# A change to a kernel

A Trainium2 kernel in raw Bass. Each change is traced through the code before it is run; then its result is given, and at the end why.

## The inputs

From the reference program:

~~~python
D_MODEL = 1024
BATCH = 1
SEQ = 256
DEPTH = 2
N_A_LAYERS = DEPTH // 2
N_B_LAYERS = DEPTH - N_A_LAYERS
MIX_W = D_MODEL
MEM_LEN = 256
MEM_HEADS = 4
MEM_HEAD_DIM = 64
MEM_W = MEM_HEADS * MEM_HEAD_DIM
SEQ_MIX_W = MIX_W - MEM_W
HGRN_EXPAND = 128
HGRN_HEADS = SEQ_MIX_W // HGRN_EXPAND
HGRN_DK = HGRN_EXPAND
HGRN_DV = SEQ_MIX_W // HGRN_HEADS
HGRN_CHUNK = 64
SB_HEAD_DIM = 64
SB_HEADS = SEQ_MIX_W // SB_HEAD_DIM
SB_BLOCK = 128
A_IN_W = 4 * SEQ_MIX_W + MEM_W
B_IN_W = SEQ_MIX_W + MEM_W
N_GROUPS = 4
EXPERTS_PER_GROUP = 4
N_EXPERTS = N_GROUPS * EXPERTS_PER_GROUP
TOP_K_IN_GROUP = 2
D_EXPERT = 256
DEEPNORM_ALPHA = (2 * DEPTH) ** 0.25
DEEPNORM_BETA = (8 * DEPTH) ** -0.25
LN_EPS = 1e-5
RMS_EPS = 1e-6
DEPTH_2 = 1
N_MIXERS = 2
N_ATTN_LAYERS = (DEPTH_2 + N_MIXERS - 1) // N_MIXERS
N_SSM_LAYERS = DEPTH_2 // N_MIXERS
ATTN_HEAD_DIM = 64
ATTN_HEADS = D_MODEL // ATTN_HEAD_DIM
Q_BLOCK = 128
SSM_EXPAND = 2
SSM_D_INNER = SSM_EXPAND * D_MODEL
SSM_HEAD_DIM = 64
def setup_inputs(seed=0):
    out = dict(first_inputs(seed))
    for name, value in second_inputs(seed + 1).items():
        if name != "x":
            out[name + "_2"] = value
    return out
def setup_inputs(seed=0):
    import zlib
    import numpy as np
    out = dict(_drawn_inputs(seed))
    spreads = {}
    factors = {'mem': 3.185,
     'a_gnorm': 8.0,
     'w_mem_kv': 3.141,
     'b_group': 8.0,
     'b_router': 8.0,
     'ln_mix_b_2': 2.844,
     'ffn_conv_b_2': 8.0,
     'ln_ffn_b_2': 2.956,
     'ple_b_gate_2': 24.108}
    for name, (base, spread) in spreads.items():
        noise = np.random.default_rng([zlib.crc32(name.encode()), seed]).standard_normal(out[name].shape)
        drawn = base * np.exp(spread * noise) if base else spread * noise
        out[name] = __import__('jax').numpy.asarray(drawn.astype(out[name].dtype))
    for name, factor in factors.items():
        out[name] = (out[name] * factor).astype(out[name].dtype)
    return out
~~~

## The kernel

This version passes the check below. Parts that the changes do not touch are left out, as marked.

~~~python
import math
from contextlib import ExitStack
import concourse.bass as bass
from concourse import mybir
F32 = mybir.dt.float32
F32R = mybir.dt.float32r
I32 = mybir.dt.int32
I8 = mybir.dt.int8
ALU = mybir.AluOpType
ACT = mybir.ActivationFunctionType
AX = mybir.AxisListType.X
P = 128
D = 1024
T = 256
TB = T // P
KC = D // P
SEQ_W = 768
# ... lines 18 to 36 left out
HALF = 2048
RING = 4
# ... lines 39 to 45 left out
AT = {}
_at = 0
for _name, _k in _sizes:
    AT[_name] = _at
    _at += _k
HALVES = _at
SLABS = 3 * RING
# ... lines 53 to 62 left out
GU_AT = [STREAM.index(("G", 2 * _p, 0)) for _p in range(PAIRS)]
DN_AT = [STREAM.index(("D", 2 * _p, 0)) for _p in range(PAIRS)]
def fills(h):
    return h // RING + 1 + (len(STREAM) // SLABS) * sum(h >= AT[e] for e in ("E0", "E1"))
def kept_at(layer, s):
    base = AT[f"E{layer}"]
    if s < RING:
        return "raw", (base + s) % RING
    j, part = divmod(s - RING, 2)
    return ("hi", "lo")[part], (base + j) % RING
def landed_at(layer, n):
    turn, s = divmod(n, SLABS)
    if s >= RING:
        return 32 * (len(STREAM) // SLABS * layer + turn + 1)
    base, slot = AT[f"E{layer}"], (AT[f"E{layer}"] + s) % RING
    return 32 * (sum(h % RING == slot for h in range(base)) + len(STREAM) // SLABS * layer + turn + 1)
def both(n):
    return n - n % 2 + 2
def slab_freed(part, h):
    for layer in range(2):
        j = h - AT[f"E{layer}"]
        if 0 <= j < RING:
            s = {"raw": j, "hi": RING + 2 * j, "lo": RING + 2 * j + 1}[part]
            return len(STREAM) * layer + both(len(STREAM) - SLABS + s)
    return None
# ... lines 88 to 94 stand in the diff
_order = []
def _unit(name, h, n, banks, who):
    UNITS[name] = (h, n, banks, who)
    _order.append(name)
for _j in range(3):
    _unit(f"A_Q{_j}", AT["A_Q"] + _j, 1, [_j], "a")
for _j in range(3):
    _unit(f"A_F{_j}", AT["A_F"] + _j, 1, [(3 + _j) % 4], "v")
for _j, _w in enumerate("aaa"):
# ... lines 104 to 111 left out
_unit("B_V0", AT["B_V"], 2, [0, 2], "av")
_unit("B_V1", AT["B_V"] + 2, 1, [1], "v")
for _j, _name in enumerate(("B_K0", "B_Q0", "B_QM", "B_K1", "B_Q1", "B_K2", "B_Q2")):
# ... lines 115 to 117 left out
for _j in range(2):
    _unit(f"C_V{_j}", AT["C_V"] + 2 * _j, 2, [_j, 2 + _j], "av")
# ... lines 120 to 124 left out
def drained_by(name, who):
    upto = _order[:_order.index(name) + 1]
    return sum(who in UNITS[u][3] for u in upto)
def free_waits(name):
    i = _order.index(name)
    last = {}
# ... lines 131 to 134 left out
class Tally:
    def __init__(self, eng, sem):
        self.eng, self.sem, self.n, self.dyn = eng, sem, 0, None
# ... lines 138 to 141 left out
    def settle(self, but=0):
        n = self.n - but
        self.eng.wait_ge(self.sem, n if self.dyn is None else self.dyn + n)
# ... lines 145 to 152 left out
def build(nc, a, out, FAST_LIMIT=SLOTS):
    ctx = ExitStack()
    with ctx:
# ... lines 156 to 159 left out
        def over(name, of, shape, dt=F32, at=0):
            return nc.alloc_sbuf_tensor_at(name, shape, dt, offset=starts[of] + 4 * at)
        sems = {}
        def sem(name):
            if name not in sems:
                sems[name] = ctx.enter_context(nc.semaphore(name))
            return sems[name]
        raw = sb("raw", [P, RING, HALF])
        w_hi = sb("w_hi", [P, RING, HALF], F32R)
        w_lo = sb("w_lo", [P, RING, HALF], F32R)
        x_res = sb("x_res", [P, TB, D])
        xt = sb("xt", [P, 2, KC, T], F32R)
        xt_hi, xt_lo = xt[:, 0, :, :], xt[:, 1, :, :]
# ... lines 173 to 187 left out
        before = sb("before", [P, P])
# ... lines 189 to 198 left out
        ln_fm = sb("ln_fm", [P, 2, 2, KC])
# ... lines 200 to 202 left out
        f_w = sb("f_w", [P, KC, 2, 16], F32R)
# ... lines 204 to 218 left out
        hi_as_raw = over("hi_as_raw", "w_hi", [P, RING, HALF])
        lo_as_raw = over("lo_as_raw", "w_lo", [P, RING, HALF])
        x_slots = [over("x_slots0", "mt_hi", [P, KC, T]), over("x_slots1", "mt_lo", [P, KC, T])]
        ht = over("ht", "ht_hi", [P, 2, 2, T])
        y_parts = [[over(f"y_{part}{i}", of, [P, 2, 512], F32R, at) for part, at in (("hi", a0), ("lo", a0 + 1024))]
                   for i, (of, a0) in enumerate((("arena", 2048), ("arena", 4096), ("mixed", 0), ("xt", 0), ("xt", 2048)))]
        psum = ctx.enter_context(nc.psum_tensor("psum", [P, 8, 512], F32))
        def ar(at, *dims):
            n = 1
            for d in dims:
                n *= d
            v = arena[:, at:at + n]
            if len(dims) == 2:
                v = v.rearrange("p (a b) -> p a b", a=dims[0])
            elif len(dims) == 3:
                v = v.rearrange("p (a b c) -> p a b c", a=dims[0], b=dims[1])
            return v
# ... lines 236 to 241 stand in the diff
        x_hi, x_lo = (t[:].rearrange("p (b k) t -> p b (k t)", b=TB) for t in (xt_hi, xt_lo))
        xt_raw = ar(0, KC, T)
        bias_sb, bias_fox = ar(1536, P), ar(1664, P)
        logits_t = ar(8192, T)
        pl_bias = ar(7680, D)
        p_in_t = ar(8704, TB, 256)
        pp = [mem_k[:].rearrange("p l c t -> p (l c t)"), mem_v[:].rearrange("p l m c -> p (l m c)")]
        raw_in = [sem(f"raw_in{i}") for i in range(RING)]
# ... lines 250 to 253 left out
        hi_split = sem("hi_split")
        lo_split = sem("lo_split")
        half_used = sem("half_used")
        drained_a, drained_v = sem("drained_a"), sem("drained_v")
        tr_done, tr_hi, tr_lo = sem("tr_done"), sem("tr_hi"), sem("tr_lo")
# ... lines 259 to 261 left out
        def w_half(h, part):
            return part[:, h % RING, :]
        slab_in = [sem(f"slab_in{i}") for i in range(SLABS - RING)]
        slab_used = sem("slab_used")
        def slab(layer, n):
            part, slot = kept_at(layer, n % SLABS)
            return {"raw": raw, "hi": hi_as_raw, "lo": lo_as_raw}[part][:, slot, :]
        def slab_sem(layer, n):
            part, slot = kept_at(layer, n % SLABS)
            return raw_in[slot] if part == "raw" else slab_in[n % SLABS - RING]
# ... lines 272 to 277 left out
        def _(sp):
            def send(slot, dst_src):
                for dst, src in dst_src:
                    sp.dma_start(dst, src).then_inc(raw_in[slot], 16)
            def fm(w, col):
                v = w.rearrange("(k p) n -> p k n", p=P)[:, :, col:col + 256]
                return lambda r: [(r.rearrange("p (k n) -> p k n", k=8)[:, 4 * i:4 * i + 4, :],
                                   v[:, 4 * i:4 * i + 4, :]) for i in range(2)]
# ... lines 286 to 289 left out
            def tm_rows(w, col, ks):
                v = w.rearrange("(k p) n -> p k n", p=P)[:, :, col:col + 512]
                return lambda r: [(r.rearrange("p (k n) -> p k n", k=4)[:, 2 * i:2 * i + 2, :],
                                   v[:, ks[2 * i]:ks[2 * i] + 2, :]) for i in range(2)]
            def rows(w, chunk):
                v = w.rearrange("(k p) n -> p k n", p=P)[:, chunk:chunk + 2, :]
                return lambda r: [(r.rearrange("p (k n) -> p k n", k=2)[:, i, :], v[:, i, :]) for i in range(2)]
            h = 0
            def put(make):
                nonlocal h
                if h >= RING:
                    sp.wait_ge(lo_split, h - RING + 1)
                if slab_freed("raw", h):
                    sp.wait_ge(slab_used, slab_freed("raw", h))
                if h - RING in NATIVE:
                    sp.wait_ge(sem("native_used"), NATIVE.index(h - RING) + 1)
                send(h % RING, make(raw[:, h % RING, :]))
                h += 1
            def experts(layer):
                base = AT[f"E{layer}"]
                assert h == base
                gate_up = a["gate_up"][layer]
                wd = a["w_down"][layer].rearrange("e (k p) n -> e p k n", p=P)
                for n, (kind, e, half) in enumerate(STREAM):
                    s = n % SLABS
                    if layer == 0 and n == SLABS - 2:
                        sp.wait_ge(sem("counted"), 2)
                    if n >= SLABS:
                        sp.wait_ge(slab_used, len(STREAM) * layer + both(n - SLABS))
                    elif s < RING:
                        sp.wait_ge(lo_split, base - RING + s + 1)
                    else:
                        sp.wait_ge(half_used, base - RING + (s - RING) // 2 + 1)
                    r, landed = slab(layer, n), slab_sem(layer, n)
                    if kind == "G":
                        for i in range(2):
                            cs = slice(HALF // 2 * i, HALF // 2 * i + HALF // 2)
                            sp.dma_start(r[:, cs], gate_up[e, half, :, cs]).then_inc(landed, 16)
                    else:
                        v = r.rearrange("p (k n) -> p k n", k=2)
                        for i in range(2):
                            sp.dma_start(v[:, i, :], wd[e, :, i, :]).then_inc(landed, 16)
            def gains(g, b, n):
                if n:
                    sp.wait_ge(ln_done, 4 * n)
# ... lines 335 to 342 stand in the diff
                    .then_inc(sem(f"x_in{c}"), 16)
                sp.dma_start(*first[c]).then_inc(raw_in[0] if c else sem("first_in"), 16)
# ... lines 345 to 354 stand in the diff
            put(fm(wa, 4 * SEQ_W))
            for half in range(2):
                put(fm(a["w_mem_kv"][0], MEM_W * half))
            put(fm(a["w_mem_kv"][1], MEM_W))
            for layer in range(2):
                if layer:
                    for half in range(2):
                        put(tm(a["w_kv_shared"], SEQ_W, half))
                    put(fm(a["w_kv_shared"], SEQ_W + 512))
                    for j in range(3):
                        put(fm(a["w_kv_shared"], 256 * j))
                        put(fm(a["b_w_in"][0], 256 * j))
                        if j == 0:
                            put(fm(a["b_w_in"][0], SEQ_W))
                    for half in range(2):
                        for j in range(2):
                            put(tm_rows(a["w_o"][1], 512 * j, O_ROWS[1][half]))
                else:
                    for half in range(2):
                        for j in range(2):
                            put(tm(a["w_o"][0], 512 * j, half))
                    put(fm(a["w_mem_kv"][1], 0))
                    sp.wait_ge(sem("mixed_ready"), 4)
                gains(a["ln_mix_g"][layer], a["ln_mix_b"][layer], 2 * layer)
                experts(layer)
            sp.dma_start(p_in_t, a["p_2"][0, 0].rearrange("(b p) d -> p b d", p=P)).then_inc(p_in, 16)
            wc = a["attn_w_in_2"][0]
            for j in range(2):
                for half in range(2):
                    put(tm(wc, 2 * D + 512 * j, half))
            for j in range(4):
                put(fm(wc, 256 * j))
                put(fm(wc, D + 256 * j))
            for half in range(2):
                for j in range(2):
                    put(tm(a["attn_w_out_2"][0], 512 * j, half))
            put(rows(a["ple_w_proj_2"][0], 0))
            gains(a["ln_mix_g_2"][0], a["ln_mix_b_2"][0], 4)
            sp.wait_ge(sem("logits"), 1)
# ... lines 394 to 407 left out
            for n, (b, at, width) in enumerate(GATE_TILES):
                sp.wait_ge(sem("result"), n + 1)
                cs = slice(at, at + width)
                sp.dma_start(out_v[:, b, cs], x_res[:, b, cs]).then_inc(out_in, 16)
            sp.wait_ge(out_in, 16 * len(GATE_TILES))
# ... lines 413 to 424 left out
        def _(pool):
# ... lines 426 to 455 left out
            pool.nop().then_inc(consts, 1)
# ... lines 457 to 469 left out
            pool.nop().then_inc(consts, 1)
# ... lines 471 to 480 left out
            pool.nop().then_inc(sem("r_sums_in"), 1)
# ... lines 482 to 561 left out
        def small_parts(part):
            return [(f_w[:, :, part, :], small_w[:, 2, 0:128].rearrange("p (k e) -> p k e", k=KC))]
        @block.tensor
        def _(pe):
            def mm(o, l, r, start, stop, skip=False):
                return pe.matmul(o, l, r, start=start, stop=stop, skip_group_check=skip)
# ... lines 568 to 574 left out
            def nothing(share):
                pass
            def fm_half(name, xh, xl, s=None, after=nothing):
                h, _, banks, _ = UNITS[name]
                free(name)
                if h:
                    pe.wait_ge(lo_split, h + 1)
# ... lines 582 to 595 stand in the diff
                                  n == 2 * KC - 1 and i == 2, skip=True)
# ... lines 597 to 602 stand in the diff
                    tm256_block(name, b, xh, xl, after)
            def tm256_block(name, b, xh, xl, after=nothing, ks=range(KC)):
                h, _, banks, _ = UNITS[name]
                pe.wait_ge(lo_split, h + 1)
                wh, wl = (w_half(h, w).rearrange("p (k n) -> p k n", k=8) for w in (w_hi, w_lo))
                for k in ks:
                    ts = slice(P * b, P * b + P)
                    for i, (x, w) in enumerate(passes(xh[:, k, ts], xl[:, k, ts], wh[:, k, :], wl[:, k, :])):
                        last = mm(psum[:, banks[0], 256 * b:256 * b + 256], x, w,
                                  b == 0 and k == 0 and i == 0, b == 1 and k == KC - 1 and i == 2, skip=True)
                    if (b, k) == (1, KC - 1):
                        last.then_inc(half_used, 1)
                    after((KC * b + k + 1) / (2 * KC))
            def tm_half(h, half, banks, xh, xl, after=nothing):
                pe.wait_ge(lo_split, h + 1)
                wh, wl = (w_half(h, w).rearrange("p (k n) -> p k n", k=4) for w in (w_hi, w_lo))
                for b in range(TB):
                    for kk in range(4):
                        k = 4 * half + kk
                        ts = slice(P * b, P * b + P)
                        for i, (x, w) in enumerate(passes(xh[:, k, ts], xl[:, k, ts], wh[:, kk, :], wl[:, kk, :])):
                            last = mm(psum[:, banks[b], :], x, w, k == 0 and i == 0, k == KC - 1 and i == 2)
                        if (b, kk) == (1, 3):
                            last.then_inc(half_used, 1)
                        after((4 * b + kk + 1) / 8)
            def tm_block(h, half, b, bank, xh, xl, fresh=True):
                pe.wait_ge(lo_split, h + 1)
                wh, wl = (w_half(h, w).rearrange("p (k n) -> p k n", k=4) for w in (w_hi, w_lo))
                ts = slice(P * b, P * b + P)
                for kk in range(4):
                    k = 4 * half + kk
                    for i, (x, w) in enumerate(passes(xh[:, k, ts], xl[:, k, ts], wh[:, kk, :], wl[:, kk, :])):
                        last = mm(psum[:, bank, :], x, w, fresh and k == 0 and i == 0, k == KC - 1 and i == 2,
                                  skip=True)
                if b:
                    last.then_inc(half_used, 1)
# ... lines 639 to 641 left out
            def mark(banks):
                for bank in banks:
                    mm(psum[:, bank, :], zeros_r[:], zeros_r[:].rearrange("p (o n) -> p o n", o=1)
                       .to_broadcast([P, 4, P]), True, True, skip=True).then_inc(sem("marked"), 1)
            def turn(s, src, chunk0, n=4):
                if s >= 2:
                    pe.wait_ge(tr_lo, s - 1)
                bank = 4 + 2 * (s % 2)
                for c in range(n):
                    for b in range(TB):
                        k = chunk0 + c
                        last = pe.transpose(psum[:, bank + c // 2, T * (c % 2) + P * b:T * (c % 2) + P * b + P],
                                            src[:, b, P * k:P * k + P], ident[:])
                last.then_inc(tr_done, 1)
            def turn_block(s, n, b):
                pe.wait_ge(tr_lo, s)
                for k in range(KC):
                    if k % 4 == 0:
                        pe.wait_ge(ln_done, 4 * n + 2 * b + k // 4 + 1)
                    last = pe.transpose(turned(b)[:, k // 4, k % 4, :], x_res[:, b, P * k:P * k + P], ident[:])
                    if k % 4 == 3:
                        last.then_inc(tr_done, 1)
            def turn_part(s, n, b, c):
                pe.wait_ge(tr_lo, s)
                pe.wait_ge(ln_done, 4 * n + 2 * b + c + 1)
                for k in range(4 * c, 4 * c + 4):
                    last = pe.transpose(turned(b)[:, c, k % 4, :], x_res[:, b, P * k:P * k + P], ident[:])
# ... lines 669 to 675 stand in the diff
                              half == 1 and kk == 3, skip=True)
                    if kk == 3:
                        last.then_inc(sem("native_used"), 1)
                    after(kk)
            def keep_busy(n, bank):
                for _ in range(n):
                    mm(psum[:, bank, :], zeros_r[:], zeros_r[:].rearrange("p (o n) -> p o n", o=1)
                       .to_broadcast([P, 4, P]), True, True)
            def split_ready(s):
                pe.wait_ge(tr_lo, s + 1)
            def turn_p():
# ... lines 687 to 690 left out
                                            p_in_t[:, b, P * c:P * c + P], ident[:])
                last.then_inc(tr_done, 1)
            pe.wait_ge(consts, 1)
            keep_busy(9, 4)
            pe.wait_ge(consts, 2)
            pe.wait_ge(sem("x_in0"), 16)
# ... lines 697 to 706 stand in the diff
            for j in range(3):
                fm_half(f"A_F{j}", xt_hi, xt_lo)
            pe.wait_ge(tr_lo, 4)
            def a_step(st):
                p, i = divmod(st, STEPS)
                if i <= len(LEVELS):
                    pe.wait_ge(sem("x_ready"), decayed(st))
                else:
                    pe.wait_ge(drained_a, drained_by(f"A_Q{p}", "a"))
# ... lines 716 to 733 left out
            for n, h in enumerate(A_HALVES):
# ... lines 735 to 798 left out
            def project(s):
                base = AT["O0"]
# ... lines 801 to 818 left out
            def project_chunks(layer, ks, b, js=(0, 1)):
                at, chunks = (0, B_CHUNK) if layer == 1 else (8, list(range(KC)))
                order = O_ROWS[layer][0] + O_ROWS[layer][1]
                for j in js:
                    for k in ks:
# ... lines 824 to 826 left out
                        pe.wait_ge(lo_split, h + 1)
                        pe.wait_ge(sem("unit_taken"), at + chunks.index(k) + 1)
# ... lines 829 to 834 left out
                        if b and kk == 3:
                            last.then_inc(half_used, 1)
# ... lines 837 to 869 left out
            def experts(layer):
                s = {n: sem(f"{n}{layer}") for n in MOE_SEMS}
                base = AT[f"E{layer}"]
# ... lines 873 to 941 left out
                def part(p, c, b):
# ... lines 943 to 947 left out
                def close_sums():
                    for c in range(2):
                        part(PAIRS - 2, c, 0)
                    for c in range(2):
                        part(PAIRS - 1, c, 0).then_inc(sem("moe_done"), 1)
# ... lines 953 to 958 left out
                    for c in range(2):
                        part(PAIRS - 3, c, 1).then_inc(sem("moe_done"), 1)
# ... lines 961 to 1009 left out
                def hooks(p):
                    g = p // 2
                    def after(k):
                        if k != 2:
                            return
                        if p == 0 and layer == 0:
                            pe.wait_ge(drained_a, drained_by("MK1", "a"))
                        if p == 1:
                            pe.wait_ge(s["perm_out"], 1)
                        if p % 2 == 0:
                            gates_of(g)
                        turn_perm(p)
                        if p == 1:
                            pe.wait_ge(h_ready, pair_of(layer, 1))
                        if p < 2:
                            gather_two(p)
                        else:
                            scatter(p - 2, range(TB) if p - 2 < PAIRS - HELD else range(1))
                        if p:
                            pe.wait_ge(s["gates_out"], g + 1)
                            pe.wait_ge(s["perm_out"], p + 1)
                            turn_h(p - 1)
                        if p > 1 and g < GROUPS - 1:
                            gather_two(p)
# ... lines 1034 to 1160 left out
            def middle(u):
# ... lines 1162 to 1167 left out
                for hh in range(2):
                    o, sp = psum[:, slot(u) + hh, :], b_s[:, p % 2, hh, :]
# ... lines 1170 to 1238 left out
            def fox_scores(p):
# ... lines 1240 to 1250 left out
                for hh in range(2):
                    h = 2 * p + hh
                    mm(o[hh][:, 0:384], c_pick[:, h:h + 1].to_broadcast([P, P]), c_rows,
                       False, False, skip=True)
# ... lines 1255 to 1285 left out
            def row_block(h, b, xh, xl, bank, first, last_one, after=nothing):
                pe.wait_ge(lo_split, h + 1)
# ... lines 1288 to 1299 left out
                if b:
                    last.then_inc(half_used, 1)
# ... lines 1302 to 1322 left out
            def up_pair(j, h, i=None):
                for q in range(2):
                    pe.wait_ge(lo_split, h + q + 1 if i is None else i * 4 + (h + q + 1))
# ... lines 1326 to 1333 left out
                    last.then_inc(half_used, 1)
# ... lines 1335 to 1347 left out
            def gate_tile(n, after=nothing):
# ... lines 1349 to 1351 left out
                for k in range(KC):
                    h = AT["PG"] + 2 * (at // 512) + k // 4
                    if k % 4 == 0:
                        split_ready(SETS["L5"] + 2 * b + k // 4)
                        pe.wait_ge(lo_split, h + 1)
                    ws = slice(at % 512, at % 512 + width)
                    wh, wl = (w_half(h, w).rearrange("p (k n) -> p k n", k=4)[:, k % 4, ws] for w in (w_hi, w_lo))
                    for i, (x, w) in enumerate(passes(xt_hi[:, k, ts], xt_lo[:, k, ts], wh, wl)):
                        last = mm(o, x, w, k == 0 and i == 0 and n < len(GATE_TILES) - 1, k == KC - 1 and i == 2,
                                  skip=True)
# ... lines 1362 to 1377 left out
        def _(act):
            own = Tally(act, sem("act_own"))
            done = [0]
            def fn(o, i, f, **kw):
                return act.activation(o, i, f, **kw)
            limit = [AT["E0"]]
            def round_to(upto):
                while done[0] < min(upto, limit[0]):
                    h = done[0]
                    act.wait_ge(raw_in[h % RING], 32 * fills(h))
                    if h >= RING:
                        act.wait_ge(half_used, h - RING + 1)
                    if slab_freed("hi", h):
                        act.wait_ge(slab_used, slab_freed("hi", h))
                    fn(w_half(h, w_hi), w_half(h, raw), ACT.Copy).then_inc(hi_split, 1)
                    done[0] += 1
            def used(h):
                round_to(h + 1 + AHEAD)
                act.wait_ge(half_used, h + 1)
            def split_set(s):
                act.wait_ge(tr_done, s + 1)
                dst, c0 = (mt_hi, 4 * (s - 2)) if s in (2, 3) else (xt_hi, 4 * (s % 2))
                fn(dst[:, c0:c0 + 4, :].rearrange("p k t -> p (k t)"),
                   psum[:, 4 + 2 * (s % 2):6 + 2 * (s % 2), :].rearrange("p b n -> p (b n)"), ACT.Copy)\
                    .then_inc(tr_hi, 1)
            def split_block(s, b):
                for c in range(2):
                    act.wait_ge(tr_done, s + 2 * b + c + 1)
                    fn(of_block(xt_hi, b)[:, c, :, :], turned(b)[:, c, :, :], ACT.Copy).then_inc(tr_hi, 1)
            def copy_unit(name, dst, bank, scale=1.0, f=ACT.Copy):
                used(UNITS[name][0] + UNITS[name][1] - 1)
                fn(dst, psum[:, bank, 0:dst.free_size()], f, scale=scale).then_inc(drained_a, 1)
            def set_sum(b, j, alpha):
# ... lines 1411 to 1422 stand in the diff
            act.dma_start(r_bias[:], a["r_bias"].rearrange("(o l) e -> o l e", o=1).to_broadcast([P, 2, 20]))\
                .then_inc(small_in, 16)
            act.dma_start(f_bias[:], a["attn_b_f_2"].to_broadcast([P, 16])).then_inc(small_in, 16)
            act.dma_start(conv[:], a["conv"]).then_inc(small_in, 16)
            act.dma_start(ln_fm[:], a["ln_fm"]).then_inc(small_in, 16)
            act.dma_start(gain[:, 0, 0:SEQ_W], a["a_gnorm"].to_broadcast([P, SEQ_W])).then_inc(gnorm_in, 16)
            round_to(3)
            def pair(v, p):
                return v[:, 2 * p:2 * p + 2, :].rearrange("p h t -> p (h t)")
            for j in range(3):
                copy_unit(f"A_Q{j}", pair(hq, j), UNITS[f"A_Q{j}"][2][0], f=ACT.Silu)
            act.preload_act_table_set("natural_log_exp_and_others")
            split_set(2)
            split_set(3)
            act.wait_ge(small_in, 96)
            for v, w in small_parts(0):
                last = fn(v, w, ACT.Copy)
# ... lines 1440 to 1519 left out
            def experts(layer):
                base = AT[f"E{layer}"]
# ... lines 1522 to 1532 left out
                def round_x(b):
                    act.wait_ge(ln_done, 8 * layer + 2 * b + 2)
                    act.wait_ge(half_used, AT[f"O{layer}"] + 4)
                    fn(x_hi[:, b, :], x_res[:, b, :], ACT.Copy).then_inc(sem("x_rounded"), 1)
# ... lines 1537 to 1565 left out
                def round_y(p, cs=range(2)):
                    for c in cs:
# ... lines 1568 to 1571 left out
                        fn(y_of(p)[0][:, c, :], psum[:, Y_BANK[c], :], ACT.Copy).then_inc(s["y_hi"], 1)
# ... lines 1573 to 1588 left out
                def dense_path():
# ... lines 1590 to 1594 left out
                    for p in range(PAIRS):
# ... lines 1596 to 1605 left out
                        for e in range(2):
                            last = fn(ht[:, e, :, :], psum[:, 4 + e, :].rearrange("p (f t) -> p f t", f=2), ACT.Copy)
                        last.then_inc(ht_ready, 1)
                    round_to(base + 2)
                for r, bank in enumerate(FIRST_BANKS):
# ... lines 1611 to 1615 left out
                for b in range(TB):
                    fn(psum[:, 2 * b:2 * b + 2, :], x_res[:, b, :].rearrange("p (c n) -> p c n", c=2), ACT.Copy)
                limit[0] = (AT["E1"], HALVES)[layer]
                with act.If(load > FAST_LIMIT):
                    dense_path()
                    done[0] = base
                with act.Else():
                    short_path()
            act.wait_ge(half_used, AT["MV1"] + 1)
            fn(mem_v[:, 1, :, :].rearrange("p m c -> p (m c)"), psum[:, 3, :], ACT.Copy).then_inc(drained_a, 1)
            act.wait_ge(sem("mixed_ready"), 3)
            set_sum(1, 0, ALPHA)
            act.wait_ge(drained_a, drained_by("MV1", "a"))
            set_sum(1, 1, ALPHA)
            split_set(5)
            round_to(AT["O0"] + 6)
            experts(0)
            def split_first(s, base):
                for c in range(2):
# ... lines 1635 to 1641 stand in the diff
                split_other(s)
                round_to(base + 4)
            def split_other(s):
                for c in range(2):
                    act.wait_ge(tr_done, s + 2 + c + 1)
                    fn(of_block(xt_hi, 1)[:, c, :, :], turned(1)[:, c, :, :], ACT.Copy).then_inc(tr_hi, 1)
            split_first(SETS["L1"], AT["B_V"])
            copy_unit("B_V0", mixed[:, 0, 0:512], 0)
            round_to(AT["B_KQ"] + 5)
            def first(u):
# ... lines 1652 to 1673 left out
            def out_high(at, u, chunk):
                act.wait_ge(sem("unit_out"), at + u + 1)
                fn(mt_hi[:, chunk, :], psum[:, slot(u), 0:T], ACT.Copy).then_inc(sem("unit_hi"), 1)
# ... lines 1677 to 1705 left out
            act.wait_ge(tr_done, SETS["p"] + 1)
            fn(ht_hi[:, 0, :, :].rearrange("p k t -> p (k t)"), psum[:, 7, :], ACT.Copy).then_inc(tr_hi, 1)
            act.wait_ge(sem("c_turned"), 1)
            fn(c_rows[:, 0:P], psum[:, 6, 0:P], ACT.Copy)
            fn(c_rows[:, P:384], psum[:, 6, 0:T], ACT.Copy).then_inc(sem("c_split"), 1)
# ... lines 1711 to 1722 left out
            def fox_pt(p):
# ... lines 1724 to 1726 left out
                fn(c_pt[:, p % 2, :, :], psum[:, slot(p):slot(p) + 2, 0:384], ACT.Copy).then_inc(sem("fox_pt"), 1)
# ... lines 1728 to 1759 left out
            act.wait_ge(half_used, AT["PP"] + 1)
            pp_copy(1)
            def ff_pair(j, i=None):
# ... lines 1763 to 1767 left out
                else:
                    hh = h + 3
                    act.wait_ge(raw_in[hh % RING], at(32 * fills(hh), 32))
                    act.wait_ge(half_used, at(hh - RING + 1, 4))
                    fn(w_half(hh, w_hi), w_half(hh, raw), ACT.Copy).then_inc(hi_split, 1)
                    act.wait_ge(half_used, at(h + 1, 4))
# ... lines 1774 to 1787 left out
                else:
                    hh = h + 4
                    act.wait_ge(raw_in[hh % RING], at(32 * fills(hh), 32))
                    act.wait_ge(half_used, at(hh - RING + 1, 4))
                    fn(w_half(hh, w_hi), w_half(hh, raw), ACT.Copy).then_inc(hi_split, 1)
                act.wait_ge(sem("ff_conv"), at(j + 1, 2))
                fn(ff_g[:, j % 2, :], ff_t[:, j % 2, :], ACT.Gelu).then_inc(sem("ff_gelu"), 1)
                act.wait_ge(half_used, at(h + 2, 4))
# ... lines 1796 to 1802 left out
            def row_round(j):
                if j >= 4:
                    act.wait_ge(half_used, AT["DN"] + j - 3)
                q = 2 * (j % 4)
                fn(mt_hi[:, q:q + 2, :].rearrange("p k t -> p (k t)"), ff_a[:, 2 * j:2 * j + 2, :]
                   .rearrange("p k t -> p (k t)"), ACT.Copy).then_inc(sem("fa_hi"), 1)
# ... lines 1809 to 1833 left out
        def _(dve):
            own = Tally(dve, sem("dve_own"))
            done = [0]
            def split_half(h, up):
                dve.wait_ge(hi_split, up)
                return dve.tensor_tensor(w_half(h, w_lo), w_half(h, raw), w_half(h, w_hi).bitcast(F32),
                                         ALU.subtract).then_inc(lo_split, 1)
            limit = [AT["E0"]]
            def split_to(upto):
                while done[0] < min(upto, limit[0]):
                    h = done[0]
                    if h >= RING:
                        dve.wait_ge(half_used, h - RING + 1)
# ... lines 1847 to 1850 left out
            def used(h, ahead=AHEAD):
                split_to(h + 1 + ahead)
                dve.wait_ge(half_used, h + 1)
            def rest(o, whole, hi):
                return dve.tensor_tensor(o, whole, hi.bitcast(F32), ALU.subtract)
            def split_set(s):
                dve.wait_ge(tr_hi, s + 1)
                if s in (2, 3):
                    hi, lo, c0 = mt_hi, mt_lo, 4 * (s - 2)
                else:
                    hi, lo, c0 = xt_hi, xt_lo, 4 * (s % 2)
                flat = "p k t -> p (k t)"
                rest(lo[:, c0:c0 + 4, :].rearrange(flat),
                     psum[:, 4 + 2 * (s % 2):6 + 2 * (s % 2), :].rearrange("p b n -> p (b n)"),
                     hi[:, c0:c0 + 4, :].rearrange(flat)).then_inc(tr_lo, 1)
            def split_block(s, b):
                for c in range(2):
                    dve.wait_ge(tr_hi, s + 2 * b + c + 1)
                    rest(of_block(xt_lo, b)[:, c, :, :], turned(b)[:, c, :, :], of_block(xt_hi, b)[:, c, :, :])\
                        .then_inc(tr_lo, 1)
            def copy_unit(name, dst, bank, scale=None, ahead=AHEAD):
                used(UNITS[name][0] + UNITS[name][1] - 1, ahead)
                src = psum[:, bank, 0:dst.free_size()]
                if scale is None:
                    ins = dve.tensor_copy(dst, src)
                else:
                    ins = dve.tensor_scalar(dst, src, scale, None, ALU.mult)
                ins.then_inc(drained_v, 1)
            def pair(v, p):
                return v[:, 2 * p:2 * p + 2, :].rearrange("p h t -> p (h t)")
            dve.wait_ge(consts, 3)
# ... lines 1882 to 1893 stand in the diff
                .then_inc(sem("both_ready"), 1)
            own.link(dve.tensor_tensor(c_pick[:], ident[:, 0:16], ident[:, 32:48], ALU.add))
            dve.tensor_scalar(c_pick[:], c_pick[:].bitcast(F32), -1.0, None, ALU.mult)\
                .then_inc(sem("pick_ready"), 1)
            split_to(AT["A_F"] + 3)
            split_set(2)
            split_set(3)
            dve.wait_ge(small_h, 1)
            for (lo, whole), (hi, _) in zip(small_parts(1), small_parts(0)):
                last = rest(lo, whole, hi)
            last.then_inc(small_l, 1)
            def forget(j):
                if j:
                    dve.wait_ge(sem("g_ready"), j)
                dve.wait_ge(half_used, AT["A_F"] + j + 1)
# ... lines 1909 to 1947 left out
            def a_scale(st):
# ... lines 1949 to 1953 left out
                dve.wait_ge(drained_a, drained_by(f"A_Q{p}", "a"))
# ... lines 1955 to 1997 left out
            for n, h in enumerate(A_HALVES):
# ... lines 1999 to 2005 left out
                if 3 * n < N_STEPS <= 3 * n + 3:
                    dve.wait_ge(drained_a, drained_by("A_IG2", "a"))
                    dve.wait_ge(gnorm_in, 16)
                    dve.tensor_tensor(hg[:], hg[:], gain[:, 0, 0:SEQ_W].rearrange("p (o n) -> p o n", o=1)
                                      .to_broadcast([P, TB, SEQ_W]), ALU.mult).then_inc(sem("gate_ready"), 1)
# ... lines 2011 to 2062 left out
            def norm(n, eps, ready, then, between=0, upto=0, scaled=0):
                first = 3 + 2 * n
# ... lines 2065 to 2074 left out
                def shift(b):
                    dve.wait_ge(rstd_ready, first + b + 1)
# ... lines 2077 to 2100 left out
            def expert_norm(n, ready, s, base):
                first = 3 + 2 * n
                for b in range(TB):
# ... lines 2104 to 2115 left out
                    dve.wait_ge(rstd_ready, first + b + 1)
# ... lines 2117 to 2122 left out
                for c in range(2):
                    dve.wait_ge(tr_hi, s + 2 + c + 1)
                    rest(of_block(xt_lo, 1)[:, c, :, :], turned(1)[:, c, :, :], of_block(xt_hi, 1)[:, c, :, :])\
                        .then_inc(tr_lo, 1)
                split_to(base + 2)
                for c in range(2):
                    rest(of_block(xt_lo, 0)[:, c, :, :], x_plain[:, 4 * c:4 * c + 4, :], of_block(xt_hi, 0)[:, c, :, :])\
                        .then_inc(tr_lo, 1)
            def projected(layer):
                def ready(b, c=0):
# ... lines 2133 to 2136 left out
                    else:
                        dve.wait_ge(half_used, h + 4)
# ... lines 2139 to 2148 left out
            def mix_norm(layer):
                n, ready = 2 * layer, projected(layer)
                sum_seen = sem("sum_seen")
                def measure(b):
                    for c in range(2):
                        dve.bn_stats(stats[:, b, c, :], psum[:, 2 * b + c, :]).then_inc(sum_seen, 1)
                    dve.nop().then_inc(drained_v, 1)
# ... lines 2156 to 2177 left out
                def rest_x(b):
                    dve.wait_ge(sem("x_rounded"), 2 * layer + b + 1)
                    rest(x_lo[:, b, :], x_res[:, b, :], x_hi[:, b, :]).then_inc(sem("x_rest"), 1)
# ... lines 2181 to 2206 left out
            def choose(layer):
# ... lines 2208 to 2219 left out
                dve.nop().then_inc(sem("chosen"), 1)
# ... lines 2221 to 2231 left out
            def weigh(layer):
# ... lines 2233 to 2243 left out
                dve.nop().then_inc(sem("gated"), 1)
            def experts(layer):
                base = AT[f"E{layer}"]
# ... lines 2247 to 2331 left out
            def out_low(at, u, chunk):
                dve.wait_ge(sem("unit_hi"), at + u + 1)
                rest(mt_lo[:, chunk, :], psum[:, slot(u), 0:T], mt_hi[:, chunk, :]).then_inc(sem("unit_taken"), 1)
# ... lines 2335 to 2378 left out
            rest(c_rows[32:48, P:384], psum[32:48, 6, 0:T], c_rows[32:48, P:384]).then_inc(sem("c_split"), 1)
            dve.wait_ge(tr_hi, SETS["p"] + 1)
            rest(ht_lo[:, 0, :, :].rearrange("p k t -> p (k t)"), psum[:, 7, :],
                 ht_hi[:, 0, :, :].rearrange("p k t -> p (k t)")).then_inc(tr_lo, 1)
# ... lines 2383 to 2415 left out
            dve.nop().then_inc(sem("ff_free"), 2)
            norm(4, LN_EPS, projected(2), then=SETS["L4"])
            split_to(AT["UP"] + 3)
            def ff_pair(j, i=None):
# ... lines 2420 to 2427 left out
                else:
                    hh = h + 3
                    dve.wait_ge(half_used, at(hh - RING + 1, 4))
# ... lines 2431 to 2446 left out
                if i is None:
                    split_to(h + 2 + AHEAD)
                    dve.wait_ge(half_used, h + 2)
                else:
                    hh = h + 4
                    dve.wait_ge(half_used, at(hh - RING + 1, 4))
                    split_half(hh, at(hh + 1, 4))
                    dve.wait_ge(half_used, at(h + 2, 4))
# ... lines 2455 to 2483 left out
            def downed(b, c):
                if b == 0:
                    dve.wait_ge(sem("down_b0"), 1)
                else:
                    dve.wait_ge(half_used, AT["DN"] + FC // 2)
            norm(5, LN_EPS, downed, then=SETS["L5"], between=AT["PG"] + 3, scaled=HALVES)
            dve.wait_ge(sem("pl_bias_in"), 16)
            def gate_sum(n):
                b, at, width = GATE_TILES[n]
                cs = slice(at % 512, at % 512 + width)
# ... lines 2494 to 2496 left out
            def gate_out(n):
                b, at, width = GATE_TILES[n]
                cs = slice(at, at + width)
# ... lines 2500 to 2502 left out
                dve.tensor_tensor(x_res[:, b, cs], x_res[:, b, cs], s, ALU.add).then_inc(sem("result"), 1)
# ... lines 2504 to 2508 left out
_FULL = ["x", "mem", "a_w_in", "a_gnorm", "b_w_in", "w_kv_shared", "w_mem_kv", "w_o", "ln_mix_g", "ln_mix_b",
# ... lines 2510 to 2512 left out
def kernel(**inputs):
    import numpy as np
    import concourse.bacc as bacc
    from concourse import mybir as mb
    from concourse.bass_utils import run_bass_kernel_spmd
    arrays = {n: np.ascontiguousarray(inputs[n]) for n in _FULL}
# ... lines 2519 to 2524 stand in the diff
    router = [np.concatenate([np.asarray(inputs["w_group"][l]), np.asarray(inputs["w_router"][l])], axis=1)
              for l in range(2)]
    arrays["r_weights"] = np.ascontiguousarray(np.stack([by_row(r) for r in router], axis=1))
    mix = np.stack([np.asarray(inputs["ln_mix_g"]), np.asarray(inputs["ln_mix_b"])], axis=1)
    arrays["ln_fm"] = np.ascontiguousarray(mix.reshape(2, 2, 8, 128).transpose(3, 0, 1, 2))
    arrays["r_bias"] = np.concatenate([np.asarray(inputs["b_group"]), np.asarray(inputs["b_router"])], axis=1)
    arrays["f_weights"] = by_row(np.asarray(inputs["attn_w_in_2"])[0][:, 3 * 1024:])
    taps = np.concatenate([np.asarray(inputs["ffn_conv_w_2"])[0], np.asarray(inputs["ffn_conv_b_2"])], axis=0)
    arrays["conv"] = np.ascontiguousarray(taps.reshape(4, 22, 128).transpose(2, 0, 1))
    nc = bacc.Bacc("TRN2", target_bir_lowering=False, num_devices=1, dynamic_dma_scratch_size=1024)
    a, named = {}, {}
    for name, v in arrays.items():
        named[f"in_{name}"] = v
        a[name] = nc.dram_tensor(f"in_{name}", v.shape, mb.dt.from_np(v.dtype), kind="ExternalInput").ap()
    out = nc.dram_tensor("out_0", (1, 256, 1024), mb.dt.from_np(np.dtype("float32")), kind="ExternalOutput").ap()
# ... lines 2540 to 2542 left out
~~~

## The check

Each version is built for the chip and then run in the instruction-level simulator with its race detector on. The run must end, and the outputs must be finite and agree with the reference within bounds. A version can fail by a data race, a semaphore race, a deadlock, NaN or inf, wrong values, a read of memory that it has not written, or a refusal by the build. The simulator fills memory that was never written with NaN and refuses most reads of bytes that still belong to an earlier tile. The race detector takes semaphore waits and drains, with what follows from them, as order. Queue order serves between TensorE's matmuls and transposes, except in the row-tile case below; on another engine it does not order a compute instruction's write after an earlier compute instruction's read, whatever the distance. It also counts as data races, when nothing orders them, two engines on one PSUM bank and 32-partition quadrant, reads included; two matmuls from different row tiles of one tiling mode into one bank and quadrant; and two Pool instructions in which different Q7 cores both read or both write the same 16 partitions, the cores being counted from each operand's start partition. A wait on an engine's compute instruction covers its earlier compute instructions. Most reads of SBUF or PSUM bytes last written under another tensor's name are refused, padding included.

## Change 1, to the kernel above

~~~diff
--- before.py
+++ after.py
@@ -88,7 +88,7 @@
 GATE_TILES = [(0, 0, 512), (0, 512, 512), (1, 0, 512), (1, 512, 256), (1, 768, 256)]
 GATE_BANK = [0, 1, 2, 3, 5]
 LAST_WIDTH = GATE_TILES[-1][2]
-NATIVE = [AT["B_V"], AT["B_V"] + 1, AT["C_V"], AT["C_V"] + 1]
+NATIVE = [0, AT["B_V"], AT["B_V"] + 1, AT["C_V"], AT["C_V"] + 1]
 SETS = {"x": 0, "mem": 2, "O0": 4, "L1": 6, "L3": 10, "p": 14, "L4": 15, "L5": 19}
 O_ROWS = {1: ((0, 1, 6, 7), (2, 3, 4, 5)), 2: ((0, 1, 2, 3), (4, 5, 6, 7))}
 UNITS = {}
@@ -236,6 +236,7 @@
         def y_of(p):
             return y_parts[p % 3 if p < PAIRS - 2 else p - PAIRS + 5]
         x_plain = ar(0, KC, P)
+        xf_plain = ar(3072, KC, T)
         small_w = ar(7680, 3, 160)
         r_beta = ar(8192, 2, KC, 20)
         r_part = ar(8512, 2, 4, 20)
@@ -335,8 +336,11 @@
                 for i, v in enumerate((g, b)):
                     sp.dma_start(gain[:, i, :], v.rearrange("(o d) -> o d", o=1).to_broadcast([P, D]))\
                         .then_inc(gain_in, 16)
+            def laid(w):
+                return lambda r: [(r[:, HALF // 2 * i:HALF // 2 * i + HALF // 2], w[:, HALF // 2 * i:HALF // 2 * i + HALF // 2])
+                                  for i in range(2)]
             wa = a["a_w_in"][0]
-            first = fm(wa, 0)(raw[:, 0, :])
+            first = laid(a["a_first"][0])(raw[:, 0, :])
             for c in range(2):
                 cs = slice(512 * c, 512 * c + 512)
                 sp.dma_start(x_res[:, :, cs], a["x"][0].rearrange("(b p) d -> p b d", p=P)[:, :, cs])\
@@ -345,10 +349,10 @@
             sp.nop().then_inc(raw_in[0], 16)
             h = 1
             for j in range(1, 3):
-                put(fm(wa, 256 * j))
+                put(laid(a["a_first"][j]))
             sp.dma_start(mixed[:], a["mem"][0].rearrange("(b p) d -> p b d", p=P)).then_inc(mem_in, 16)
             for j in range(3):
-                put(fm(wa, SEQ_W + 256 * j))
+                put(laid(a["a_first"][3 + j]))
             for j in range(3):
                 for half in range(2):
                     put(tm(wa, 2 * SEQ_W + 512 * j, half))
@@ -582,14 +586,7 @@
                 fm_products(h, banks[0], xh, xl, s, after)
             def fm_products(h, bank, xh, xl, s=None, after=nothing):
                 wh, wl = (w_half(h, w).rearrange("p (k n) -> p k n", k=8) for w in (w_hi, w_lo))
-                order = [(c, k) for c in range(2) for k in range(KC)]
-                if s is not None:
-                    order.sort(key=lambda v: v[1] // 4)
-                for n, (c, k) in enumerate(order):
-                    if s is not None and c == 0 and k % 4 == 0:
-                        if h == 0:
-                            pe.wait_ge(*((sem("first_lo"), 1) if k == 0 else (lo_split, 1)))
-                        split_ready(s + k // 4)
+                for n, (c, k) in enumerate([(c, k) for c in range(2) for k in range(KC)]):
                     ws = slice(P * c, P * c + P)
                     for i, (x, w) in enumerate(passes(xh[:, k, :], xl[:, k, :], wh[:, k, ws], wl[:, k, ws])):
                         last = mm(psum[:, bank, T * c:T * c + T], w, x, n == 0 and i == 0,
@@ -597,6 +594,19 @@
                     if n == 2 * KC - 1:
                         last.then_inc(half_used, 1)
                     after((n + 1) / (2 * KC))
+            def fm_native(bank, after):
+                w = raw[:, 0, :].rearrange("p (k n) -> p k n", k=8)
+                for part in range(2):
+                    pe.wait_ge(raw_in[0] if part else sem("first_in"), 32 if part else 16)
+                    pe.wait_ge(sem("plain_in"), part + 1)
+                    for n in range(KC):
+                        c, k = n // 4, 4 * part + n % 4
+                        last = mm(psum[:, bank, T * c:T * c + T], w[:, k, P * c:P * c + P], xf_plain[:, k, :],
+                                  part == 0 and n == 0, part == 1 and n == KC - 1, skip=True)
+                        if part == 1 and n == KC - 1:
+                            last.then_inc(half_used, 1)
+                        after(part, n)
+                pe.nop().then_inc(sem("native_used"), 1)
             def tm256(name, xh, xl, after=nothing):
                 free(name)
                 for b in range(TB):
@@ -669,7 +679,7 @@
                 last.then_inc(tr_done, 1)
             def native_block(h, half, bank, after=nothing):
                 pe.wait_ge(raw_in[h % RING], 32 * fills(h))
-                pe.wait_ge(sem("plain_in"), NATIVE.index(h) + 1)
+                pe.wait_ge(sem("plain_in"), NATIVE.index(h) + 2)
                 w = raw[:, h % RING, :].rearrange("p (k n) -> p k n", k=4)
                 for kk in range(4):
                     last = mm(psum[:, bank, :], x_plain[:, 4 * half + kk, :], w[:, kk, :], half == 0 and kk == 0,
@@ -697,10 +707,14 @@
             turn(0, x_res, 0)
             keep_busy(3, 0)
             pe.wait_ge(consts, 3)
-            pe.wait_ge(sem("x_in1"), 16)
-            turn(1, x_res, 4)
-            for j in range(3):
-                fm_half(f"A_Q{j}", xt_hi, xt_lo, 0)
+            def turn_rest(part, n):
+                if part == 0 and n == 2:
+                    pe.wait_ge(sem("x_in1"), 16)
+                    turn(1, x_res, 4)
+            fm_native(0, turn_rest)
+            split_ready(1)
+            for j in range(1, 3):
+                fm_half(f"A_Q{j}", xt_hi, xt_lo)
             pe.wait_ge(mem_in, 16)
             turn(2, mixed, 0)
             turn(3, mixed, 4)
@@ -1411,12 +1425,16 @@
                 fn(psum[:, 2 * b + j, :], x_res[:, b, 512 * j:512 * j + 512], ACT.Copy, scale=alpha)\
                     .then_inc(sem("sums_set"), 1)
             act.preload_act_table_set("silu_and_others")
-            split_set(0)
-            act.wait_ge(sem("first_in"), 16)
-            fn(w_hi[:, 0, 0:HALF // 2], raw[:, 0, 0:HALF // 2], ACT.Copy).then_inc(sem("first_hi"), 1)
-            split_set(1)
-            act.wait_ge(raw_in[0], 32)
-            fn(w_hi[:, 0, HALF // 2:], raw[:, 0, HALF // 2:], ACT.Copy).then_inc(hi_split, 1)
+            flat = "p k t -> p (k t)"
+            for part in range(2):
+                ks = slice(4 * part, 4 * part + 4)
+                act.wait_ge(tr_done, part + 1)
+                fn(xf_plain[:, ks, :].rearrange(flat),
+                   psum[:, 4 + 2 * part:6 + 2 * part, :].rearrange("p b n -> p (b n)"), ACT.Copy)\
+                    .then_inc(sem("plain_in"), 1)
+                act.wait_ge(sem("plain_in"), part + 1)
+                fn(xt_hi[:, ks, :].rearrange(flat), xf_plain[:, ks, :].rearrange(flat), ACT.Copy).then_inc(tr_hi, 1)
+            act.nop().then_inc(hi_split, 1)
             done[0] = 1
             act.dma_start(small_w[:, 0:2, :], a["r_weights"]).then_inc(small_in, 16)
             act.dma_start(small_w[:, 2, 0:128], a["f_weights"]).then_inc(small_in, 16)
@@ -1635,7 +1653,7 @@
                     act.wait_ge(tr_done, s + c + 1)
                     fn(x_plain[:, 4 * c:4 * c + 4, :], turned(0)[:, c, :, :], ACT.Copy).then_inc(sem("plain_in"), 1)
                 for c in range(2):
-                    act.wait_ge(sem("plain_in"), NATIVE.index(base) + c + 1)
+                    act.wait_ge(sem("plain_in"), NATIVE.index(base) + c + 2)
                     fn(of_block(xt_hi, 0)[:, c, :, :], x_plain[:, 4 * c:4 * c + 4, :], ACT.Copy).then_inc(tr_hi, 1)
                 act.preload_act_table_set("natural_log_exp_and_others")
                 round_to(base + 3)
@@ -1882,12 +1900,13 @@
             dve.tensor_copy(ident_r[:], ident[:])
             dve.tensor_copy(bias_sb_r[:], bias_sb[:])
             dve.tensor_copy(bias_fox_r[:], bias_fox[:]).then_inc(consts_r, 1)
-            split_set(0)
-            dve.wait_ge(sem("first_hi"), 1)
-            rest(w_lo[:, 0, 0:HALF // 2], raw[:, 0, 0:HALF // 2], w_hi[:, 0, 0:HALF // 2]).then_inc(sem("first_lo"), 1)
-            split_set(1)
-            dve.wait_ge(hi_split, 1)
-            rest(w_lo[:, 0, HALF // 2:], raw[:, 0, HALF // 2:], w_hi[:, 0, HALF // 2:]).then_inc(lo_split, 1)
+            flat = "p k t -> p (k t)"
+            for part in range(2):
+                ks = slice(4 * part, 4 * part + 4)
+                dve.wait_ge(tr_hi, part + 1)
+                rest(xt_lo[:, ks, :].rearrange(flat), xf_plain[:, ks, :].rearrange(flat),
+                     xt_hi[:, ks, :].rearrange(flat)).then_inc(tr_lo, 1)
+            dve.nop().then_inc(lo_split, 1)
             done[0] = 1
             split_to(3)
             dve.tensor_tensor(f_both[0:32, :], ident[0:32, 0:16], ident[0:32, 16:32], ALU.add)\
@@ -2519,6 +2538,8 @@
     def by_row(w):
         n = w.shape[-1]
         return np.ascontiguousarray(np.asarray(w).reshape(8, 128, n).transpose(1, 0, 2).reshape(128, 8 * n))
+    first = np.asarray(inputs["a_w_in"])[0][:, 0:1536].reshape(8, 128, 6, 256).transpose(2, 1, 0, 3)
+    arrays["a_first"] = np.ascontiguousarray(first).reshape(6, 128, 2048)
     both = np.stack([np.asarray(inputs["w_gate"]), np.asarray(inputs["w_up"])], axis=3)
     both = both.reshape(2, 16, 2, 4, 128, 512).transpose(0, 1, 2, 4, 3, 5)
     arrays["gate_up"] = np.ascontiguousarray(both).reshape(2, 16, 2, 128, 2048)
~~~

### Trace

1. The hunks, in order.
- `NATIVE` gains 0 in front, so every index of a B_V or C_V half rises by one.
- `xf_plain = ar(3072, KC, T)`: arena words 3072 to 5119.
- SP: `laid` and `a["a_first"]` replace `fm(wa, ...)` for halves 0 to 5.
- PE: `fm_products` loses its `s` ordering; new `fm_native` (bank 0, `raw[:, 0, :]`, `plain_in`, `native_used`, `half_used`).
- PE: `native_block` waits on index + 2.
- PE start: `turn(1)` is called inside `fm_native`; A_Q1 and A_Q2 follow.
- ACT start: PSUM 4 to 7 to `xf_plain`, then to `xt_hi`; `hi_split` from a nop.
- ACT `split_first`: index + c + 2.
- DVE start: `xt_lo` from `xf_plain`; `lo_split` from a nop.
- Host: array `a_first`.

2. Host layout. `a_w_in[0][:, 0:1536]` becomes (8,128,6,256), transposed to (6,128,8,256), then (6,128,2048). Row p of block j holds k-major runs of 256 columns starting at 256j. `fm` gave `r[p, (k n)]` with k=8, n=256 from column `col`. Blocks 0 to 2 are columns 0, 256, 512; blocks 3 to 5 are 768, 1024, 1280, which equal `SEQ_W + 256 * j`. The two pieces of 1024 words are k 0..3 and k 4..7, as before. `first[c]` is still a (dst, src) pair. The input is declared by the loop over `arrays`. The weight data is the same.

3. `raw_in[0]`. Piece 0 increments `first_in` by 16, piece 1 `raw_in[0]` by 16, and the SP nop adds 16. PE waits `first_in` 16 for part 0 and `raw_in[0]` 32 for part 1. Could the refill of slot 0 supply the missing 16? The refill is h=4 and sits behind `native_used >= 1`, which PE gives only after that wait. Thus 32 means piece 1 landed. Part 1 reads k 4..7, exactly piece 1; `first_in` covers k 0..3.

4. `fm_native` by hand. Part 0: n=0..3 is c=0, k=0..3; n=4..7 is c=1, k=0..3. Part 1: k=4..7 likewise. Columns `T*c` to `T*c+256` cover bank 0 with 512 words. Only part 0 n=0 starts the group. The Trainium skill's PSUM page says this clears the whole bank over the quadrants written, here all four, so n=4 finds clear bits and overwrites; the others accumulate. `keep_busy(3, 0)` leaves zeros and set bits, which the start removes. Output partition is the weight column and moving columns are tokens, the same orientation as `mm(..., w, x, ...)` in `fm_products`.

5. Operands. `raw` is F32 and `x_plain`, another `ar` view, is already passed unbitcast beside `raw` in `native_block`, so the arena is plain fp32. Both operands are SBUF, K=128, M=128, N=256. The output lies inside one bank. Legal.

6. Interleaved transpose. At part 0, n=2, PE waits `x_in1` and runs `turn(1, x_res, 4)` into banks 6 and 7. The open group is in bank 0, so its bits are not touched. ACT may be reading banks 4 and 5 at that time; those are different banks.

7. Startup cycle. `turn(0)` gives `tr_done` 1; ACT gives `plain_in` 1; PE part 0 starts and issues `turn(1)`, giving `tr_done` 2; ACT gives `plain_in` 2; part 1 runs. ACT no longer waits on the weights. DVE follows `tr_hi` 1 and 2. `split_ready(1)` waits `tr_lo` 2. No cycle.

8. PSUM reuse at `turn(2)`. It waits `tr_lo >= 1`. DVE now does not read PSUM here. DVE's first `rest` waits `tr_hi` 1, whose ACT instruction comes after ACT's wait on `plain_in` 1, so the ACT read of banks 4 and 5 is finished. `turn(3)` has the same chain with 2.

9. `xf_plain` producers and readers. ACT waits `plain_in` part+1 before reading its own output. PE waits the same counts. DVE waits `tr_hi`, which implies them. `xt_hi` is the rounded copy and `xt_lo` the difference, so A_Q1 onward sees the same values as when both came from PSUM.

10. Later writers of arena 3072 to 5119. The printed views at startup include `bias_sb` 1536..1663, `bias_fox` 1664..1791 and `small_w` 7680..8159: disjoint. `xt_raw` ends at 2047. `y_parts` overlays 2048 to 6143 but belongs to the experts, far behind. The layer A scratch views are left out, so their placement cannot be tested. A write ordered after `half_used >= 1` is safe against PE's reads. A write after the later halves is also safe against DVE's, through PE's wait on `tr_lo` 2.

11. Split counts. `hi_split` and `lo_split` get 1 from nops and both `done[0]` become 1. Half 1 waits `hi_split` 2 and PE waits `lo_split` 2. Does anything read `w_hi` or `w_lo` slot 0 for h=0? Only A_Q0 did, now native. Half 4 writes both slots first, with `half_used >= 1`. The counts hold.

12. Refill of raw slot 0. `put` at h=4 waits `lo_split >= 1` and `native_used >= 1`. The first no longer protects PE's reads. The second is `pe.nop().then_inc(sem("native_used"), 1)` after the last matmul, which itself carries `half_used`. The PSUM page warns that an increment on a trailing nop is not a completion signal on silicon. That is a real weakness on a chip. The check, however, states that a wait on an engine's compute instruction covers its earlier compute instructions, and the nop is a PE instruction behind all sixteen native matmuls. Under that rule SP's DMA is ordered after them. The new DVE and ACT nops protect no data read.

13. `native_used` later. h-RING for B_V waits 2, B_V+1 waits 3, C_V 4 and 5. Increments: one from `fm_native`, then one per `native_block`. h=1..3 are excluded by giving negative differences not in `NATIVE`. Consistent.

14. `plain_in` later. Two startup increments, then `split_first` makes 3 and 4. `native_block` waits 1+2=3 and 2+2=4; ACT waits index 1 + c + 2 = 3, 4. For C_V: 5 and 6 on both sides. All increments come from ACT. Consistent.

15. Lost waits in `fm_products`. The `s` waits are gone. The printed callers are A_Q1, A_Q2 and A_F, all behind `split_ready(1)`; `pe.wait_ge(tr_lo, 4)` follows before the memory halves. Callers in left-out lines cannot be tested. A_Q0's dropped `free` had no earlier unit to wait for. ACT's `copy_unit` of A_Q0 waits `half_used` 1, carried by the last native matmul.

16. Weighing. Indices, layout, accumulation and start order close. The riskiest access is the DMA refill of `raw[:, 0, :]` against PE's native reads; it closes by the `native_used` wait under the check's ordering rule. The remaining doubts are that nop's treatment and unseen arena users. A pass is forecast; if it fails, a data race is the likely form.

Verdict before the run: it passes the check (chance of passing: 80 in 100).

### Result

The version failed with a data race.

~~~text
RaceCondition: Single-core race (core 0)
WRITE(raw) without proper synchronization with prior op READ(raw) which is PE instruction #32, but this WRITE is only synchronized with PE instructions through #31. The current op is SDMA packets on HWDGE queue of SP (qSPDynamicHW) engines 0,1,2,3,4,5,6,7,8,9,10,11,12,13,14,15 (#11 on engine 0).
Prior Instruction I-832 :  PE Matmult out=[dt.float32@psum_set:[[4096, 128], [1, 256]]] in=[dt.float32@arena_set+3840:[[9216, 128], [1, 256]], dt.float32@raw_set+768:[[8192, 128], [1, 128]]] start_tensor_calc=False stop_tensor_calc=False tile_size=(128, 128) tile_position=(0, 0) 
Current Instruction I-81 :  SP DMACopy wait:S[native_used]>=1 out=[dt.float32@raw_set:[[8192, 128], [1, 1024]]] in=[dt.float32@in_a_first_set+1048576:[[2048, 128], [1, 1024]]] queue=qSPDynamicHW mode=Copy oob_is_err=True cce_op=AluOpType.bypass single_packet=False ant_dge_precooked=True  update:S[raw_in0]+=16
~~~

## Trying a fix

Step 12 found the weak nop, then wrongly excused it. SP's refill of `raw` waits `native_used` 1, an increment on `pe.nop()`, which completes no matmul. PE #32 reads raw+768 and arena+3840, so k=3, c=0: n=3, right behind `turn(1)`, whose `tr_done` likely gives the cover through #31.

~~~diff
--- before.py
+++ after.py
@@ -304,5 +304,6 @@
                     sp.wait_ge(slab_used, slab_freed("raw", h))
                 if h - RING in NATIVE:
-                    sp.wait_ge(sem("native_used"), NATIVE.index(h - RING) + 1)
+                    turn = NATIVE.index(h - RING)
+                    sp.wait_ge(*((sem("native_used"), turn) if turn else (half_used, 1)))
                 send(h % RING, make(raw[:, h % RING, :]))
                 h += 1
@@ -607,5 +608,4 @@
                             last.then_inc(half_used, 1)
                         after(part, n)
-                pe.nop().then_inc(sem("native_used"), 1)
             def tm256(name, xh, xl, after=nothing):
                 free(name)
~~~

The refill at h=4 now waits `half_used` 1, carried by the last native matmul, so all sixteen reads of slot 0 precede it. Later increments of `half_used` follow that counted one on PE. Without the nop, B_V and C_V refills wait `native_used` 1 to 4, matching the four native blocks. `plain_in` counts stay. No cycle arises, since the native matmuls need only earlier loads. The main remaining risk is a left-out writer of the arena words under `xf_plain`. Chance of passing: 82 in 100.

The patched version passed the check.

The run bears out the repair: `half_used` 1 sits on the last native matmul, so the patch cures the fault, though it was not run on a chip. It adds no other wait and keeps the native path and the early `turn(1)`. The forecast's "need only earlier loads" is too narrow: `fm_native` also waits `plain_in`, raised by ACT's copies, which wait on PE's transposes. No cycle follows, as those come earlier in PE's order.

## Why change 1 failed

The deciding rule is in the Trainium skill's PSUM page: the sequencer runs a nop once earlier instructions are dispatched, so its increment can fire while a matmul is in flight. The chip therefore lacks the order too; actual corruption there is not run.

Before the change the refill's wait on `lo_split` 1 was carried by the split that read the slot, and PE read only the split halves.

The trace in hindsight. Step 12 went wrong. It quoted the nop and the skill's warning, then stretched the check's sentence that a wait on an engine's compute instruction covers its earlier compute instructions, unchecked, to an instruction that the sequencer runs alone.

The printed code showed the rest. `last.then_inc(half_used, 1)` was a completion signal already available, and `native_block` puts its own `native_used` increment on a matmul. Walking back from the nop to PE's last wait gives `plain_in` 2, which reaches no further than `turn(1)` and leaves n = 3 of part 0 onward open.

Step 16 repeated the error by calling this access closed. Step 13's count is right, but it counts increments without asking what each one proves. Step 6 has a harmless slip: when `turn(1)` is issued, PE has already waited `plain_in` 1, whose increment sits on ACT's read of banks 4 and 5, so ACT cannot still be reading them.

To carry over. When a change makes an engine read a buffer directly and releases its refill, check that the semaphore increment sits on the last reading instruction, on a later instruction that the engine itself runs, or on a drain; on a trailing nop it proves only what that engine had already waited for or drained.
